# A change to a kernel

A Trainium2 kernel in raw Bass. Each change is traced through the code before it is run; then its result is given, and at the end why.

## The inputs

From the reference program:

~~~python
D_MODEL = 2048
BATCH = 1
SEQ = 512
DEPTH = 1
BLOCK = 128
ROPE_THETA = 10000.0
LN_EPS = 1e-5
A_HEADS = 16
A_KV_HEADS = 2
A_GROUP = A_HEADS // A_KV_HEADS
A_HEAD_DIM = 64
A_WINDOW = 128
A_WIDTH = A_HEADS * A_HEAD_DIM
A_KV_WIDTH = A_KV_HEADS * A_HEAD_DIM
B_PATTERNS = ((128, 1), (512, 4), (2048, 16))
B_N_GROUPS = len(B_PATTERNS)
B_HEADS_PER_GROUP = 4
B_HEAD_DIM = 128
B_GROUP_WIDTH = B_HEADS_PER_GROUP * B_HEAD_DIM
B_QKV_WIDTH = B_N_GROUPS * B_GROUP_WIDTH
B_OUT_WIDTH = B_GROUP_WIDTH
N_BRANCHES = 2
IN_SIZES = (A_WIDTH, A_KV_WIDTH, A_KV_WIDTH, A_WIDTH,
            B_QKV_WIDTH, B_QKV_WIDTH, B_QKV_WIDTH, B_OUT_WIDTH,
            D_MODEL, D_MODEL)
D_IN = sum(IN_SIZES)
IN_OFFSETS = tuple(int(o) for o in np.cumsum(IN_SIZES)[:-1])
DN_ALPHA = float((2 * DEPTH) ** 0.25)
DN_BETA = float((8 * DEPTH) ** -0.25)
kernel_name = "hybrid_swa_sink_dilated_gated_deepnorm"
_drawn_inputs = setup_inputs
def setup_inputs(seed: int = 0) -> dict:
    key = jax.random.key(seed)
    ks = jax.random.split(key, 10)
    x = jax.random.normal(ks[0], (BATCH, SEQ, D_MODEL), jnp.float32)
    positions = jnp.broadcast_to(jnp.arange(SEQ, dtype=jnp.int32)[None, :], (BATCH, SEQ))
    col_scale = np.concatenate([
        np.full((n,), DN_BETA if i in (2, 6) else 1.0, np.float32) for i, n in enumerate(IN_SIZES)])
    w_in = (jax.random.normal(ks[1], (DEPTH, D_MODEL, D_IN), jnp.float32)
            * (D_MODEL ** -0.5) * jnp.asarray(col_scale))
    b_gate = 0.01 * jax.random.normal(ks[2], (DEPTH, N_BRANCHES, D_MODEL), jnp.float32)
    sinks = 0.5 * jax.random.normal(ks[3], (DEPTH, A_HEADS), jnp.float32)
    w_pa = jax.random.normal(ks[4], (DEPTH, A_WIDTH, D_MODEL), jnp.float32) * (A_WIDTH ** -0.5) * DN_BETA
    w_pb = jax.random.normal(ks[5], (DEPTH, B_OUT_WIDTH, D_MODEL), jnp.float32) * (B_OUT_WIDTH ** -0.5) * DN_BETA
    w_out = jax.random.normal(ks[6], (DEPTH, D_MODEL, D_MODEL), jnp.float32) * (D_MODEL ** -0.5) * DN_BETA
    ln_g = 1.0 + 0.02 * jax.random.normal(ks[7], (DEPTH, D_MODEL), jnp.float32)
    ln_b = 0.02 * jax.random.normal(ks[8], (DEPTH, D_MODEL), jnp.float32)
    return {"x": x, "positions": positions, "w_in": w_in, "b_gate": b_gate, "sinks": sinks,
            "w_pa": w_pa, "w_pb": w_pb, "w_out": w_out, "ln_g": ln_g, "ln_b": ln_b}
def setup_inputs(seed=0):
    import zlib
    import numpy as np
    out = dict(_drawn_inputs(seed))
    spreads = {}
    factors = {'w_in': 3.684,
     'b_gate': 27.455,
     'sinks': 37.309,
     'w_pa': 5.534,
     'w_pb': 6.467,
     'w_out': 4.201,
     'ln_g': 7.989,
     'ln_b': 8.087}
    for name, (base, spread) in spreads.items():
        noise = np.random.default_rng([zlib.crc32(name.encode()), seed]).standard_normal(out[name].shape)
        drawn = base * np.exp(spread * noise) if base else spread * noise
        out[name] = __import__('jax').numpy.asarray(drawn.astype(out[name].dtype))
    for name, factor in factors.items():
        out[name] = (out[name] * factor).astype(out[name].dtype)
    return out
~~~

## The kernel

This version passes the check below. Parts that the changes do not touch are left out, as marked.

~~~python
from contextlib import ExitStack
import concourse.bass as bass
from concourse import mybir
F32 = mybir.dt.float32
F32R = mybir.dt.float32r
I32 = mybir.dt.int32
ALU = mybir.AluOpType
ACT = mybir.ActivationFunctionType
P = 128
SEQ = 512
D = 2048
NR = 4
KT = D // P
A_HEADS, A_KV, A_DH = 16, 2, 64
B_GROUPS, B_HEADS, B_DH = 3, 4, 128
A_WIDTH = A_HEADS * A_DH
KV_WIDTH = A_KV * A_DH
GW = B_HEADS * B_DH
QA = 0
KA = QA + A_WIDTH
GA = KA + 2 * KV_WIDTH
QB = GA + A_WIDTH
KB = QB + B_GROUPS * GW
VB = KB + B_GROUPS * GW
GB = VB + B_GROUPS * GW
MG = GB + GW
ALPHA = 2.0 ** 0.25
EPS = 1e-5
A_SCALE = A_DH ** -0.5
B_SCALE = B_DH ** -0.5
MASKED = -1.0e30
RING = 4
LOADS = 4
SLOT = 1024
PRO_JOBS = 12
A_ITERS, A_JOBS, A_UNITS = 4, 8, 8
B_JOBS, B_UNITS = 24, 4
M_ITERS, M_JOBS = 8, 12
O_ITERS, O_JOBS = 4, 8
WARM_UP = 40
AHEAD = 2
def job_a(i): return i * A_JOBS + PRO_JOBS
def job_b(h): return h * B_JOBS + (PRO_JOBS + A_ITERS * A_JOBS)
def job_m(n): return n * M_JOBS + (PRO_JOBS + A_ITERS * A_JOBS + B_HEADS * B_JOBS)
def job_o(n): return n * O_JOBS + (PRO_JOBS + A_ITERS * A_JOBS + B_HEADS * B_JOBS + M_ITERS * M_JOBS)
def fills_a(bank, i): return i
def fills_b(bank, h): return h * (3 if bank < 3 else 2) + fills_a(bank, A_ITERS)
def fills_m(bank, n): return n * 2 + fills_b(bank, B_HEADS)
def fills_o(bank, n): return n + fills_m(bank, M_ITERS)
def ropes_a(i, tile): return i * 2 + (1 + tile)
def ropes_b(h, tile): return h * 6 + (1 + 2 * A_ITERS + tile)
def unit_a(i): return i * A_UNITS
def unit_b(h): return h * B_UNITS + A_ITERS * A_UNITS
def stages(starts, usual, first=None):
    plan = {}
    for k, name in ((0, "normalise"), (2, "values"), (1, "turn_probs"), (3, "scores")):
        for u, start in enumerate(starts):
            late = (first if first and u == 0 else usual) + (0,)
            plan.setdefault(start + late[k], []).append((name, u))
    return plan
A_PLAN = stages([u * 3 for u in range(A_UNITS)], (2, 3, 5), (3, 5, 6))
B_PLAN = stages([1 + u * 5 for u in range(B_UNITS)], (3, 4, 7))
B_PLAN_MERGE = stages([u * 3 for u in range(B_UNITS)], (1, 2, 4))
def groups(spec, together=2):
    job = 0
    for g, (jobs, banks, *tail) in enumerate(spec):
        apart, last_banks = jobs - together, tail[0] if tail else banks
        blocks = [(q, bank, bank == banks[0], bank == banks[-1]) for q in range(apart) for bank in banks]
        blocks += [(q, bank, bank == last_banks[0], bank == last_banks[-1]) for bank in last_banks for q in range(apart, jobs)]
        for n, (q, bank, opens, _) in enumerate(blocks):
            yield job + q, g, q, bank, q == 0, q == jobs - 1, opens, n == 0 or blocks[n - 1][3]
        job += jobs
A_BLOCKS = list(groups([(8, (0, 1, 2, 3))]))
B_BLOCKS = list(groups([(8, (0, 1, 2)), (8, (3, 0, 1, 2), (0, 1, 2, 3)), (8, (0, 1, 2, 3))]))
ROPE_PLAN = {g + 1: (b[1], b[3]) for g, b in enumerate(B_BLOCKS) if b[5] and b[1] < 2 and b[3] < 3}
ROPE_PLAN_FIRST = {g + (2 if b[1] == 0 and b[3] < 2 else 1): (b[1], b[3])
                   for g, b in enumerate(B_BLOCKS) if b[5] and b[1] < 2 and b[3] < 3}
M_BLOCKS = list(groups([(4, (0, 1)), (4, (2, 3)), (2, (0, 1)), (2, (2, 3))], 1))
O_BLOCKS = list(groups([(8, (0, 1, 2, 3))], 1))
O_BLOCKS_LAST = list(groups([(8, (0, 1, 2, 3))], RING))
LN_SPLIT = (1024, 896, 896, 1408)
LN_FIRST = 1024
def build(nc, xT, x, pos, w_in, gate_bias, sinks, w_pa, w_pb, w_out, ln_g, ln_b, rope_rows, mask_a_in, mask_b_in, out):
    with ExitStack() as ctx:
        base = (nc.sbuf_base + 63) // 64 * 64
        fence = ctx.enter_context(nc.sbuf_tensor("arena", [P, (nc.sbuf_usable_end - base - 64) // 4], F32))
        del fence
        top = [base]
        def at(name, offset, shape, dt=F32):
            return nc.alloc_sbuf_tensor_at(name, shape, dt, offset=offset)
        def sb(name, shape, dt=F32):
            n = 4
            for s in shape[1:]:
                n *= s
            where, top[0] = top[0], top[0] + (n + 31) // 32 * 32
            assert top[0] <= nc.sbuf_usable_end
            return at(name, where, shape, dt)
        def sem(name):
            return ctx.enter_context(nc.semaphore(name))
# ... lines 100 to 102 left out
        og_at = top[0]
# ... lines 104 to 107 left out
        q_b, k_b = sb("q_b", [P, B_GROUPS, SEQ]), sb("k_b", [P, B_GROUPS, SEQ])
        branch_at = top[0]
        v_b = sb("v_b", [P, NR, B_GROUPS * B_DH])
        mask_b = sb("mask_b", [P, NR * SEQ + 2 * P])
        probs_b = sb("probs_b", [P, SEQ + 2 * P])
        gate_b = sb("gate_b", [P, SEQ])
        q_a = at("q_a", branch_at, [P, 2, SEQ])
        gate_a = at("gate_a", branch_at + 4096, [P, 2, SEQ])
        v_hi_a, v_lo_a = (at(n, branch_at + where, [P, 4, A_KV, P], F32R)
                          for n, where in (("v_hi_a", 8192), ("v_lo_a", 12288)))
        mask_a = at("mask_a", branch_at + 16384, [P, 2 * P])
        probsT_lo = at("probsT_lo", branch_at + 17408, [P, 4, P], F32R)
        probs_a = at("probs_a", shared_at + 6144, [P, 2, 2, 2 * P + 1])
        q_split = at("q_split", og_at + 8 * 2048, [P, 4, SEQ], F32R)
        k_hi_a, k_lo_a = (at(n, og_at + 4 * 12 * SEQ + 8 * 2048 + where, [P, A_KV, SEQ], F32R)
# ... lines 123 to 139 left out
        rope_col = sb("rope_col", [P, 2])
        gbias = sb("gbias", [P, 2 * KT])
        sink_row = sb("sink_row", [P, A_HEADS])
        sink_scaled, sink_now = sb("sink_scaled", [P, A_HEADS]), sb("sink_now", [P, 4])
        rowmax, negmax = sb("rowmax", [P, 2, 2]), sb("negmax", [P, 2, 2])
        denom, rdenom = sb("denom", [P, 2, 2]), sb("rdenom", [P, 2, 2])
        stats = sb("stats", [P, NR, O_ITERS, 6])
        variance, root, correction = sb("variance", [P, NR]), sb("root", [P, NR]), sb("correction", [P, NR])
        meanvar, rstd, shift = sb("meanvar", [P, NR, 2]), sb("rstd", [P, NR]), sb("shift", [P, NR])
        acc = [ctx.enter_context(nc.psum_tensor(f"acc{b}", [P, SEQ], F32)) for b in range(4)]
        ps_scores = ctx.enter_context(nc.psum_tensor("ps_scores", [P, 2 * SEQ], F32))
        ps_turn = ctx.enter_context(nc.psum_tensor("ps_turn", [P, SEQ], F32))
        ps_out = ctx.enter_context(nc.psum_tensor("ps_out", [P, SEQ], F32))
# ... lines 153 to 160 left out
        sink_step, sink_set = sem("sink_step"), sem("sink_set")
        swapped, rope_parts, rope_done = sem("swapped"), sem("rope_parts"), sem("rope_done")
        v_out, v_turned, v_hi_ready, v_a_ready = sem("v_out"), sem("v_turned"), sem("v_hi_ready"), sem("v_a_ready")
        k_split, q_hi_done, q_ready = sem("k_split"), sem("q_hi_done"), sem("q_ready")
        sig_ready, rows_copied = sem("sig_ready"), sem("rows_copied")
        masked_ready = sem("masked_ready")
        scores_ready, rowmax_ready, negmax_ready = sem("scores_ready"), sem("rowmax_ready"), sem("negmax_ready")
        probs_ready, probsT_psum, probsT_ready = sem("probs_ready"), sem("probsT_psum"), sem("probsT_ready")
        probsT_rest, recip_ready, normalised = sem("probsT_rest"), sem("recip_ready"), sem("normalised")
        out_psum, out_gated = sem("out_psum"), sem("out_gated")
# ... lines 171 to 183 left out
        def by_block(t):
            return t.rearrange("p (b r j) -> p r b j", b=4, r=NR)
        def by_residue(t):
            return t.rearrange("p (r b j) -> p r b j", b=4, r=NR)
        def twice(t):
            return t.rearrange("p b v (c d) -> p (b v) c d", c=2)
        def turned_v():
            return ps_turn.rearrange("p (n d) -> p n d", d=A_DH).unsqueeze(2).to_broadcast([P, 8, 2, A_DH])
        def swap_place(first, group, tile):
            if first and group == 0 and tile > 0:
                return q_a[:, tile - 1, :]
            return shifted_odd[:] if (3 * group + tile) % 2 else shifted[:]
# ... lines 196 to 198 left out
            def job(n, first, off, pieces):
                slot = off % RING
                loads = reversed(list(pieces(raw[:, slot, :])))
                if not first:
                    sp.wait_ge(lo_done, n + (off - RING + 1 - PRO_JOBS + 4))
                for dst, src in loads:
                    sp.dma_start(dst, src).then_inc(raw_in[slot], 16)
            def wait_split(n):
                m, part = divmod(n, 3)
                if part == 0:
                    sp.wait_ge(lo_done, m + 1)
                else:
                    sp.wait_ge(x_lo_done, 2 * m + part)
            def halves(dst, src):
                return [(dst[h:h + P // 2], src[h:h + P // 2]) for h in (0, P // 2)]
            def load_a(i, q):
                def pieces(t):
                    for half, col in enumerate((QA, GA)):
                        for k in range(2):
                            c = 512 * half + 256 * k
                            src = w_in_v[:, 2 * q + k, col:col + A_WIDTH].rearrange("p (v c) -> p v c", v=A_KV)
                            yield (t[:, c:c + 256].rearrange("p (v c) -> p v c", v=A_KV), src[:, :, bass.ds(i * P, P)])
                return pieces
# ... lines 222 to 246 left out
            def load_o(n, q):
                return lambda t: [part for k in range(2)
                                  for part in halves(t[:, 512 * k:512 * k + 512], w_out_v[:, 2 * q + k, bass.ds(n * 512, 512)])]
# ... lines 250 to 270 left out
            def iter_a(i, done):
                for q in range(done, A_JOBS):
                    job(job_a(i), False, q, load_a(i, q))
            def iter_b(h, first):
                for k in range(B_JOBS):
                    job(job_b(h), False, k, load_b(h, k // 8, k % 8))
                    if first and k == 15:
                        sp.wait_ge(og_ready, 2 * A_ITERS)
                        sp.dma_start(mask_b[:], mask_b_in).then_inc(mask_b_in_sem, 16)
            def iter_m(n):
                for k in range(M_JOBS):
                    g, q = ((0, k) if k < 4 else (1, k - 4) if k < 8 else (2, k - 8) if k < 10 else (3, k - 10))
                    job(job_m(n), False, k, load_m(n, g, q))
# ... lines 284 to 316 left out
        def _(pool):
            nc.gpsimd.memset(ident[:], 0.0).then_inc(ident_step, 1)
            pool.wait_ge(ident_step, 1)
            nc.gpsimd.affine_select(out=ident[:], in_=ident[:], compare_op=ALU.not_equal, fill=1.0, base=0,
                                    pattern=[[-1, P]], channel_multiplier=1).then_inc(ident_step, 1)
            def low(dst, slot, hi, n):
                pool.wait_ge(hi_done, n + 1)
                left, right = slice(0, SLOT // 2), slice(SLOT // 2, SLOT)
                nc.gpsimd.tensor_tensor(dst[:, left], raw[:, slot, left], hi[:, left].bitcast(F32), ALU.subtract)
                nc.gpsimd.tensor_tensor(dst[:, right], raw[:, slot, right], hi[:, right].bitcast(F32), ALU.subtract)\
                    .then_inc(lo_done, 1)
# ... lines 328 to 333 left out
            for r in range(NR):
                columns = z[:, r, LN_SPLIT[r]:D]
                pool.wait_ge(centred, r + 1)
                nc.gpsimd.tensor_tensor(columns, columns, g_row[:, LN_SPLIT[r]:D], ALU.mult).then_inc(finished, 1)
                pool.wait_ge(finished, 2 * r + 1)
                nc.gpsimd.tensor_tensor(columns, columns, b_row[:, LN_SPLIT[r]:D], ALU.add).then_inc(finished, 1)
        @block.scalar
        def _(act):
            def high(n, off):
                s = off % RING
                act.wait_ge(raw_in[s], n * (16 * LOADS // RING) +
                            (16 * LOADS * (off // RING + 1) - 16 * (LOADS - 1) * PRO_JOBS // RING))
                act.wait_ge(slot_used, n + (off - 2 * RING - RING + 1))
                nc.scalar.activation(w_hi[:, s, :], raw[:, s, :], ACT.Copy).then_inc(hi_done, 1)
            def exps_a(u, a):
                lo, buf = P if u % 4 == 0 else 0, u % 2
                act.wait_ge(negmax_ready, a + 1)
                for hh in range(2):
                    s = probs_a[:, buf, hh, lo:2 * P + 1]
                    e = nc.scalar.activation(s, s, ACT.Exp, bias=negmax[:, buf, hh:hh + 1], scale=A_SCALE,
                                             accum_out=denom[:, buf, hh:hh + 1])
                e.then_inc(probs_ready, 1)
            def exps_b(u, a):
                act.wait_ge(negmax_ready, a + 1)
                nc.scalar.activation(probs_b[:], probs_b[:], ACT.Exp, bias=negmax[:, u % 2, 0:1], scale=B_SCALE,
                                     accum_out=denom[:, u % 2, 0:1]).then_inc(probs_ready, 1)
            def normalise_b(u, a):
                act.wait_ge(recip_ready, a + 1)
                nc.scalar.activation(probs_b[:], probs_b[:], ACT.Copy, scale=rdenom[:, u % 2, 0:1]).then_inc(normalised, 1)
            def probs_out(kind, u, a):
                act.wait_ge(probsT_psum, a + 1)
                if kind == "b" or u:
                    act.wait_ge(out_psum, a)
                c = 2 if kind == "a" and u % 4 == 0 else 0
                dst = (probsT_hi if kind == "a" else probsT)[:, c:4, :]
                src = ps_turn[:, c * P:4 * P].rearrange("p (c q) -> p c q", q=P)
                nc.scalar.activation(dst, src, ACT.Copy).then_inc(probsT_ready, 1)
            def q_high(i):
                act.wait_ge(rope_done, ropes_a(i, 2))
                for hh in range(2):
                    rows = slice(A_DH * hh, A_DH * hh + A_DH)
                    nc.scalar.activation(q_split[rows, 2 + hh, :], q_a[rows, 1, :], ACT.Copy).then_inc(q_hi_done, 1)
            def attend(kind, plan, g, first_unit, i, between=None):
                if kind == "a" and g == 4:
                    q_high(i)
                for stage, u in plan.get(g, ()):
                    if stage == "scores":
                        if between:
                            between()
                        (exps_a if kind == "a" else exps_b)(u, first_unit + u)
                    if stage == "normalise" and kind == "b":
                        normalise_b(u, first_unit + u)
                    if stage == "turn_probs":
                        probs_out(kind, u, first_unit + u)
            for n in range(PRO_JOBS):
                m, part = divmod(n, 3)
                act.wait_ge(raw_in[n % RING], 16 * (n // RING + 1))
                k = 4 * m + 2 * (part - 1)
                dst = w_hi[:, m, :] if part == 0 else x_hi[:, k:k + 2, :].rearrange("p k c -> p (k c)")
                nc.scalar.activation(dst, raw[:, n % RING, :], ACT.Copy).then_inc(hi_done, 1)
            for off in range(AHEAD):
                high(job_a(0), off)
            def swap_halves(dst, src, half, done):
                if not (isinstance(done, int) and done == 0):
                    act.wait_ge(rope_done, done)
                for k in range(P // half):
                    last = nc.scalar.activation(dst[half * k:half * (k + 1), :],
                                                src[half * (k ^ 1):half * ((k ^ 1) + 1), :], ACT.Copy)
                last.then_inc(swapped, 1)
            low_half, high_half = slice(0, P // 2), slice(P // 2, P)
            def sines_a():
                act.wait_ge(table_arg, 2)
                for rows in (low_half, high_half):
                    c = nc.scalar.activation(cos_a[rows, :], rest_cos[low_half, :], ACT.Sin)
                c.then_inc(table_done, 1)
                for rows in (low_half, high_half):
                    c = nc.scalar.activation(sin_a[rows, :], rest_sin[low_half, :], ACT.Sin, scale=rope_col[low_half, 1:2])
                c.then_inc(table_done, 1)
            def sines_b():
                for rows in (low_half, high_half):
                    c = nc.scalar.activation(cos_b[rows, :], rest_cos[high_half, :], ACT.Sin)
                c.then_inc(table_done, 1)
                for rows, sign in ((low_half, -1.0), (high_half, 1.0)):
                    c = nc.scalar.activation(sin_b[rows, :], rest_sin[high_half, :], ACT.Sin, scale=sign)
                c.then_inc(table_done, 1)
            def iter_a(i, with_attention):
                for g, (job, _, _, bank, _, last, opens, _) in enumerate(A_BLOCKS):
                    if with_attention:
                        attend("a", A_PLAN, g, unit_a(i - 1), i - 1)
                    if not with_attention and g == 2:
                        act.wait_ge(kv_full, 2)
                        nc.scalar.activation(by_block(vT_a[:]), by_residue(ps_out[:]), ACT.Copy).then_inc(v_out, 1)
                        swap_halves(shifted[:], ps_scores[:, 0:SEQ], 32, 0)
# ... lines 427 to 441 left out
                            act.wait_ge(og_ready, i * 2 + (bank - 3))
                        nc.scalar.activation(by_block(gate_a[:, bank - 2, :]), by_residue(acc[bank][:]), ACT.Sigmoid)\
                            .then_inc(sig_ready, 1)
                    if opens:
                        high(job_a(i), job + AHEAD)
            def swap_first():
                act.wait_ge(full[0], fills_b(0, 0) + 1)
                swap_halves(shifted[:], acc[0][:], 64, ropes_b(0, 0))
            def iter_b(h, first):
                for g, (job, group, _, bank, _, last, opens, _) in enumerate(B_BLOCKS):
# ... lines 452 to 463 left out
                    if last and group == 1 and bank == 3:
                        act.wait_ge(full[3], fills_b(3, h) + 1)
                        act.wait_ge(og_ready, h + 2 * A_ITERS)
                        nc.scalar.activation(gate_b[:], acc[3][:], ACT.Sigmoid).then_inc(sig_ready, 1)
                    if last and group == 2:
                        act.wait_ge(full[bank], fills_b(bank, h) + (3 if bank < 3 else 2))
# ... lines 470 to 492 left out
            def merged_high(lo, hi, ready):
                act.wait_ge(merged_ready, ready)
                act.wait_ge(full[3], fills_m(3, M_ITERS - 1) + 1)
                nc.scalar.activation(x_hi[:, lo:hi, :], merged[:, lo:hi, :], ACT.Copy).then_inc(merged_hi_ready, 1)
            def iter_o(n, last_iter):
                for g, (job, _, _, bank, _, last, opens, _) in enumerate(O_BLOCKS):
                    if opens and not (last_iter and job + AHEAD >= O_JOBS):
                        high(job_o(n), job + AHEAD)
# ... lines 501 to 532 left out
        def _(dve):
            step = [0]
            def chain(instruction):
                step[0] += 1
                instruction.then_inc(table_step, 1)
                dve.wait_ge(table_step, step[0])
# ... lines 539 to 544 left out
            def reduce_angle(dst, src, unit, offset):
                chain(nc.vector.tensor_scalar(turns[:], src, 1.0 / (two_pi * unit), offset, ALU.mult, ALU.add))
                chain(nc.vector.tensor_scalar(turns[:], turns[:], magic, -magic, ALU.add, ALU.add))
                for k, c in enumerate((c1, c2, c3)):
                    chain(nc.vector.scalar_tensor_tensor(dst, turns[:], -c * unit, src if k == 0 else dst,
                                                         ALU.mult, ALU.add))
            def x_low(e):
                n = 3 * (e // 2) + 1 + e % 2
                dve.wait_ge(hi_done, n + 1)
                lo, hi = (t[:, 2 * e:2 * e + 2, :].rearrange("p k c -> p (k c)") for t in (x_lo, x_hi))
                nc.vector.tensor_tensor(lo, raw[:, n % RING, :], hi.bitcast(F32), ALU.subtract).then_inc(x_lo_done, 1)
            for e in range(8):
                x_low(e)
# ... lines 558 to 561 left out
            for rest, turn in ((rest_cos, 0.25), (rest_sin, 0.0)):
                reduce_angle(rest[:], angle[:], 1.0, turn)
                chain(nc.vector.tensor_scalar(rest[:], rest[:], two_pi * turn, -pi, ALU.add, ALU.max))
                nc.vector.tensor_scalar(rest[:], rest[:], pi, None, ALU.min).then_inc(table_arg, 1)
            dve.wait_ge(small_in, 48)
            nc.vector.tensor_scalar(sink_scaled[:], sink_row[:], 1.0 / A_SCALE, None, ALU.mult).then_inc(sink_step, 1)
            dve.wait_ge(sink_step, 1)
            dve.wait_ge(table_done, 2)
            def rope(dst, swapped_src, src, src_full, src_free, filled, done, branch, cos, sin):
                to_order, from_order = (by_block, by_residue) if branch == "a" else (lambda t: t, lambda t: t)
                dve.wait_ge(src_full, filled)
                dve.wait_ge(swapped, done + 1)
                nc.vector.tensor_tensor(to_order(dst), from_order(src), from_order(cos[:]), ALU.mult).then_inc(rope_parts, 1)
                nc.vector.tensor_tensor(swapped_src, swapped_src, sin[:], ALU.mult).then_inc(src_free, 1)
                dve.wait_ge(rope_parts, done + 1)
                dve.wait_ge(src_free, filled)
                nc.vector.tensor_tensor(to_order(dst), to_order(dst), from_order(swapped_src), ALU.add).then_inc(rope_done, 1)
            def mask_max_a(u, a):
                j, b, buf = *divmod(u, 4), u % 2
                lo = P if b == 0 else 0
                dve.wait_ge(scores_ready, a + 1)
                if u >= 2:
                    dve.wait_ge(probsT_psum, a - 1)
                nc.vector.tensor_copy(probs_a[:, buf, :, 2 * P:2 * P + 1], sink_now[:, 2 * j:2 * j + 2].unsqueeze(2))
                nc.vector.tensor_tensor(probs_a[:, buf, :, lo:2 * P], ps_scores[:].rearrange("p (h k) -> p h k", h=2)[:, :, lo:2 * P],
                                        mask_a[:, lo:2 * P].unsqueeze(1).to_broadcast([P, 2, 2 * P - lo]), ALU.add)\
                    .then_inc(masked_ready, 1)
                dve.wait_ge(masked_ready, a + 1)
                nc.vector.tensor_reduce(rowmax[:, buf, :], probs_a[:, buf, :, lo:2 * P + 1], mybir.AxisListType.X, ALU.max)\
                    .then_inc(rowmax_ready, 1)
                dve.wait_ge(rowmax_ready, a + 1)
                nc.vector.tensor_scalar(negmax[:, buf, :], rowmax[:, buf, :], -A_SCALE, None, ALU.mult)\
                    .then_inc(negmax_ready, 1)
            def mask_max_b(u, a):
                dve.wait_ge(scores_ready, a + 1)
                dve.wait_ge(probsT_psum, a)
                nc.vector.tensor_tensor(probs_b[:, 0:SEQ], ps_scores[:, 0:SEQ], mask_b[:, u * SEQ:(u + 1) * SEQ], ALU.add)
                nc.vector.tensor_tensor(probs_b[:, SEQ:SEQ + 2 * P], ps_scores[:, SEQ:SEQ + 2 * P],
                                        mask_b[:, NR * SEQ:NR * SEQ + 2 * P], ALU.add).then_inc(masked_ready, 1)
                dve.wait_ge(masked_ready, a + 1)
                nc.vector.tensor_reduce(rowmax[:, u % 2, 0:1], probs_b[:], mybir.AxisListType.X, ALU.max)\
                    .then_inc(rowmax_ready, 1)
                dve.wait_ge(rowmax_ready, a + 1)
                nc.vector.tensor_scalar(negmax[:, u % 2, 0:1], rowmax[:, u % 2, 0:1], -B_SCALE, None, ALU.mult)\
                    .then_inc(negmax_ready, 1)
            def normalise(kind, u, a):
                j = u % 2
                dve.wait_ge(probs_ready, a + 1)
                n = 2 if kind == "a" else 1
                nc.vector.reciprocal(rdenom[:, j, 0:n], denom[:, j, 0:n]).then_inc(recip_ready, 1)
                if kind == "b":
                    return
                dve.wait_ge(recip_ready, a + 1)
                for hh in range(n):
                    p = probs_a[:, j, hh, (P if u % 4 == 0 else 0):2 * P]
                    last = nc.vector.tensor_scalar(p, p, rdenom[:, j, hh:hh + 1], None, ALU.mult)
                last.then_inc(normalised, 1)
            def probs_rest(kind, u, a):
                if kind == "a":
                    c = 2 if u % 4 == 0 else 0
                    dve.wait_ge(probsT_ready, a + 1)
                    if u:
                        dve.wait_ge(out_psum, a)
                    nc.vector.tensor_tensor(probsT_lo[:, c:4, :], ps_turn[:, c * P:4 * P].rearrange("p (c q) -> p c q", q=P),
                                            probsT_hi[:, c:4, :].bitcast(F32), ALU.subtract).then_inc(probsT_rest, 1)
                else:
                    dve.wait_ge(probsT_psum, a + 1)
                    dve.wait_ge(out_psum, a)
                    nc.vector.tensor_copy(probsT[:, 4:6, :],
                                          ps_scores[:, SEQ + 2 * P:2 * SEQ].rearrange("p (c q) -> p c q", c=2))\
                        .then_inc(probsT_rest, 1)
            def split_gated(kind, gated, tile, done):
                hi, lo = (t[:, bass.ds(tile, 1), :].rearrange("p t s -> p (t s)") for t in (og_hi, og_lo))
                if kind == "a":
                    hi, lo, gated = by_residue(hi), by_residue(lo), by_block(gated)
                nc.vector.tensor_copy(hi, gated).then_inc(og_hi_ready, 1)
                dve.wait_ge(og_hi_ready, done + 1)
                nc.vector.tensor_tensor(lo, gated, hi.bitcast(F32), ALU.subtract).then_inc(og_ready, 1)
            def gate_out(kind, u, a, i):
                dve.wait_ge(out_psum, a + 1)
                j, b = divmod(u, 4)
                if kind == "a":
                    for hh in range(2):
                        g = gate_a[half[hh], j, b * P:(b + 1) * P]
                        last = nc.vector.tensor_tensor(g, ps_out[half[hh], hh * P:hh * P + P], g, ALU.mult)
                else:
                    g = gate_b[:, u * P:(u + 1) * P]
                    last = nc.vector.tensor_tensor(g, ps_out[:, 0:P], g, ALU.mult)
                last.then_inc(out_gated, 1)
                if kind == "a" and b == 3:
                    dve.wait_ge(out_gated, a + 1)
                    split_gated(kind, gate_a[:, j, :], i + A_ITERS * j, i * 2 + j)
                if kind == "b" and u == 3:
                    dve.wait_ge(out_gated, a + 1)
                    split_gated(kind, gate_b[:], i + 2 * A_ITERS, i + 2 * A_ITERS)
            def attend(kind, plan, g, first_unit, i):
                if kind == "a" and g == 0:
                    nc.vector.tensor_copy(sink_now[:], sink_scaled[:, bass.ds(i * 4, 4)]).then_inc(sink_set, 1)
                    dve.wait_ge(sink_set, i + 1)
                if kind == "b" and g == 0:
                    dve.wait_ge(mask_b_in_sem, 16)
                for stage, u in plan.get(g, ()):
                    a = first_unit + u
                    if stage == "scores":
                        (mask_max_a if kind == "a" else mask_max_b)(u, a)
                    elif stage == "normalise":
                        normalise(kind, u, a)
                    elif stage == "turn_probs":
                        probs_rest(kind, u, a)
                    elif stage == "values":
                        gate_out(kind, u, a, i)
                if kind == "a" and g == 7:
                    split_q(1, i * 2)
            def gate(dst, src, bank, done):
                dve.wait_ge(sig_ready, done + 1)
                nc.vector.tensor_tensor(dst, src, dst, ALU.mult).then_inc(free[bank], 1)
            dve.wait_ge(v_hi_ready, 1)
            nc.vector.tensor_tensor(twice(v_lo_a), turned_v(), twice(v_hi_a).bitcast(F32), ALU.subtract).then_inc(v_a_ready, 1)
# ... lines 680 to 682 left out
            for kv in range(A_KV):
                for hh in range(2):
                    nc.vector.tensor_copy(k_hi_a[half[hh], kv, :], k_rot[half[kv], :]).then_inc(k_split, 1)
            dve.wait_ge(k_split, 4)
            for kv in range(A_KV):
# ... lines 688 to 690 left out
            def split_q(j, done):
                dve.wait_ge(rope_done, done + 2 + j)
                if j == 0:
                    for hh in range(2):
                        nc.vector.tensor_copy(q_split[half[hh], hh, :], q_a[half[hh], 0, :]).then_inc(q_hi_done, 1)
                dve.wait_ge(q_hi_done, done * 2 + (2 * j + 2))
                for hh in range(2):
                    nc.vector.tensor_tensor(q_split[half[1 - hh], 2 * j + hh, :], q_a[half[hh], j, :],
                                            q_split[half[hh], 2 * j + hh, :].bitcast(F32), ALU.subtract).then_inc(q_ready, 1)
            def iter_a(i, with_attention):
                for g, (job, _, _, bank, _, last, opens, _) in enumerate(A_BLOCKS):
                    if with_attention:
                        attend("a", A_PLAN, g, unit_a(i - 1), i - 1)
                    if A_BLOCKS[g - 1][2:4] == (A_JOBS - 1, 0):
                        rope_q(i, 0)
                        if with_attention:
                            dve.wait_ge(scores_ready, unit_a(i) - A_UNITS // 2)
                        split_q(0, i * 2)
                    if A_BLOCKS[g - 1][2:4] == (A_JOBS - 1, 1):
                        if with_attention:
                            dve.wait_ge(scores_ready, unit_a(i))
                        rope_q(i, 1)
                    if last and bank >= 2:
                        gate(by_block(gate_a[:, bank - 2, :]), by_residue(acc[bank][:]), bank, i * 2 + (bank - 2))
            def rope_q(i, j):
                rope(q_a[:, j, :], (shifted, shifted_a)[j][:], acc[j][:], full[j], free[j], fills_a(j, i) + 1, ropes_a(i, j), "a", cos_a, sin_a)
            def iter_b(h, first):
                for g, (job, group, _, bank, _, last, opens, _) in enumerate(B_BLOCKS):
# ... lines 719 to 723 left out
                    if done_group < 2:
                        if not first and done_group == 0 and tile == 0:
                            dve.wait_ge(scores_ready, unit_b(h))
                        rope((q_b, k_b)[done_group][:, tile, :], swap_place(first, done_group, tile), acc[tile][:],
                             full[tile], free[tile], fills_b(tile, h) + (done_group + 1), ropes_b(h, 3 * done_group + tile), "b", cos_b, sin_b)
# ... lines 729 to 754 left out
            def merged_low(lo, hi, ready):
                dve.wait_ge(merged_hi_ready, ready)
                nc.vector.tensor_tensor(x_lo[:, lo:hi, :], merged[:, lo:hi, :], x_hi[:, lo:hi, :].bitcast(F32),
                                        ALU.subtract).then_inc(merged_lo_ready, 1)
# ... lines 759 to 837 left out
            def x_moving(k):
                return x_hi[:, k, :], x_lo[:, k, :]
# ... lines 840 to 849 left out
            def scores_b(u):
                q = slice(u * P, u * P + P)
                nc.tensor.matmul(ps_scores[:, 0:SEQ], q_b[:, 0, q], k_b[:, 0, :], start=True, stop=True)
                nc.tensor.matmul(ps_scores[:, SEQ:SEQ + P], q_b[:, 1, q], k_b[:, 1, q], start=True, stop=True)
                nc.tensor.matmul(ps_scores[:, SEQ + P:SEQ + 2 * P], q_b[:, 2, q], k_b[:, 2, q], start=True, stop=True)\
                    .then_inc(scores_ready, 1)
            def attend(kind, plan, g, first_unit, i):
                for stage, u in plan.get(g, ()):
                    a = first_unit + u
                    if stage == "scores":
                        if kind == "a":
                            if u % 4 == 0:
                                pe.wait_ge(q_ready, i * 4 + (u // 2 + 2))
                            if u:
                                pe.wait_ge(negmax_ready, a)
                            scores_a(u)
                        else:
                            if u == 0:
                                pe.wait_ge(rope_done, ropes_b(i, 6))
                            pe.wait_ge(negmax_ready, a)
                            pe.wait_ge(probsT_rest, a)
                            scores_b(u)
                    elif stage == "turn_probs":
                        pe.wait_ge(normalised, a + 1)
                        if kind == "b" or u:
                            pe.wait_ge(probsT_ready, a)
                            pe.wait_ge(probsT_rest, a)
                        if kind == "a":
                            for hh in range(2):
                                for kb in ((1,) if u % 4 == 0 else (0, 1)):
                                    c = (2 * kb + hh) * P
                                    last = nc.tensor.transpose(ps_turn[:, c:c + P], probs_a[:, u % 2, hh, kb * P:kb * P + P],
                                                               ident[:])
                        else:
                            for c in range(6):
                                dst = ps_turn[:, c * P:c * P + P] if c < 4 else ps_scores[:, (c + 2) * P:(c + 3) * P]
                                last = nc.tensor.transpose(dst, probs_b[:, c * P:c * P + P], ident[:])
                        last.then_inc(probsT_psum, 1)
                    elif stage == "values":
                        pe.wait_ge(probsT_ready, a + 1)
                        pe.wait_ge(probsT_rest, a + 1)
                        if kind == "b" or u:
                            pe.wait_ge(out_gated, a)
                        if kind == "a":
                            j, b = divmod(u, 4)
                            kbs = (1,) if b == 0 else (0, 1)
                            for kb in kbs:
                                for n, (v, p) in enumerate(((v_hi_a, probsT_hi), (v_hi_a, probsT_lo), (v_lo_a, probsT_hi))):
                                    last = nc.tensor.matmul(ps_out[:, 0:2 * P], v[:, b - 1 + kb, j, :],
                                                            p[:, 2 * kb:2 * kb + 2, :].rearrange("p c q -> p (c q)"),
                                                            start=kb == kbs[0] and n == 0, stop=kb == 1 and n == 2)
                        else:
                            if u == 0:
                                for bank in range(4):
                                    pe.wait_ge(free[bank], fills_b(bank, i + 1))
                            for c in range(6):
                                tile, grp = (c, 0) if c < 4 else (u, c - 3)
                                last = nc.tensor.matmul(ps_out[:, 0:P], v_b[:, tile, grp * P:grp * P + P], probsT[:, c, :],
                                                        start=c == 0, stop=c == 5)
                        last.then_inc(out_psum, 1)
# ... lines 910 to 923 left out
            def ready(n, off):
                pe.wait_ge(lo_done, n + (off + 1 - PRO_JOBS + 4))
# ... lines 926 to 1014 left out
def kernel(x, positions, w_in, b_gate, sinks, w_pa, w_pb, w_out, ln_g, ln_b):
# ... lines 1016 to 1019 left out
        np.asarray(a) for a in (x, positions, w_in, b_gate, sinks, w_pa, w_pb, w_out, ln_g, ln_b))
# ... lines 1021 to 1023 left out
                          np.where(p % 64 < 32, -1.0, 1.0)], axis=1).astype(np.float32)
    in_block = (4 * np.arange(32)[None, :] + np.arange(NR)[:, None]).reshape(-1)
    dist = in_block[:, None] - np.concatenate([in_block - P, in_block])[None, :]
    mask_a = np.where((dist >= 0) & (dist < 128), 0.0, MASKED).astype(np.float32)
    far = t.reshape(NR, P)[:, :, None] - t[None, None, :]
    near = np.where((far >= 0) & (far <= 128), 0.0, MASKED).transpose(1, 0, 2).reshape(P, NR * SEQ)
    step = p[:, None] - p[None, :]
    by4 = np.where(step >= 0, 0.0, MASKED)
    by16 = np.where((step >= 0) & (step % 4 == 0), 0.0, MASKED)
    mask_b = np.concatenate([near, by4, by16], axis=1).astype(np.float32)
    arrays = {
        "xT": np.ascontiguousarray(x[0].T[:, t]),
        "x": x[0],
# ... lines 1037 to 1044 left out
    args = [nc.dram_tensor(n, a.shape, mybir.dt.from_np(a.dtype), kind="ExternalInput").ap() for n, a in arrays.items()]
    out = nc.dram_tensor("out", (1, SEQ, D), F32, kind="ExternalOutput").ap()
# ... lines 1047 to 1050 left out
~~~

## The check

Each version is built for the chip and then run in the instruction-level simulator with its race detector on. The run must end, and the outputs must be finite and agree with the reference within bounds. A version can fail by a data race, a semaphore race, a deadlock, NaN or inf, wrong values, a read of memory that it has not written, or a refusal by the build. The simulator fills memory that was never written with NaN and refuses most reads of bytes that still belong to an earlier tile. The race detector takes semaphore waits and drains, with what follows from them, as order. Queue order serves between TensorE's matmuls and transposes, except in the row-tile case below; on another engine it does not order a compute instruction's write after an earlier compute instruction's read, whatever the distance. It also counts as data races, when nothing orders them, two engines on one PSUM bank and 32-partition quadrant, reads included; two matmuls from different row tiles of one tiling mode into one bank and quadrant; and two Pool instructions in which different Q7 cores both read or both write the same 16 partitions, the cores being counted from each operand's start partition. A wait on an engine's compute instruction covers its earlier compute instructions. Most reads of SBUF or PSUM bytes last written under another tensor's name are refused, padding included.

## Change 1, to the kernel above

~~~diff
--- before.py
+++ after.py
@@ -73,7 +73,7 @@
 A_BLOCKS = list(groups([(8, (0, 1, 2, 3))]))
 B_BLOCKS = list(groups([(8, (0, 1, 2)), (8, (3, 0, 1, 2), (0, 1, 2, 3)), (8, (0, 1, 2, 3))]))
 ROPE_PLAN = {g + 1: (b[1], b[3]) for g, b in enumerate(B_BLOCKS) if b[5] and b[1] < 2 and b[3] < 3}
-ROPE_PLAN_FIRST = {g + (2 if b[1] == 0 and b[3] < 2 else 1): (b[1], b[3])
+ROPE_PLAN_FIRST = {g + ((4, 3, 2)[b[3]] if b[1] == 0 else 1): (b[1], b[3])
                    for g, b in enumerate(B_BLOCKS) if b[5] and b[1] < 2 and b[3] < 3}
 M_BLOCKS = list(groups([(4, (0, 1)), (4, (2, 3)), (2, (0, 1)), (2, (2, 3))], 1))
 O_BLOCKS = list(groups([(8, (0, 1, 2, 3))], 1))
@@ -108,15 +108,15 @@
         q_b, k_b = sb("q_b", [P, B_GROUPS, SEQ]), sb("k_b", [P, B_GROUPS, SEQ])
         branch_at = top[0]
         v_b = sb("v_b", [P, NR, B_GROUPS * B_DH])
-        mask_b = sb("mask_b", [P, NR * SEQ + 2 * P])
+        mask_b = sb("mask_b", [P, NR, SEQ + 2 * P])
         probs_b = sb("probs_b", [P, SEQ + 2 * P])
-        gate_b = sb("gate_b", [P, SEQ])
+        gate_b = at("gate_b", og_at + 23 * 2048, [P, SEQ])
         q_a = at("q_a", branch_at, [P, 2, SEQ])
         gate_a = at("gate_a", branch_at + 4096, [P, 2, SEQ])
         v_hi_a, v_lo_a = (at(n, branch_at + where, [P, 4, A_KV, P], F32R)
                           for n, where in (("v_hi_a", 8192), ("v_lo_a", 12288)))
-        mask_a = at("mask_a", branch_at + 16384, [P, 2 * P])
-        probsT_lo = at("probsT_lo", branch_at + 17408, [P, 4, P], F32R)
+        mask_a = at("mask_a", branch_at + 16384, [P, 2 * P + 1])
+        probsT_lo = at("probsT_lo", branch_at + 17440, [P, 4, P], F32R)
         probs_a = at("probs_a", shared_at + 6144, [P, 2, 2, 2 * P + 1])
         q_split = at("q_split", og_at + 8 * 2048, [P, 4, SEQ], F32R)
         k_hi_a, k_lo_a = (at(n, og_at + 4 * 12 * SEQ + 8 * 2048 + where, [P, A_KV, SEQ], F32R)
@@ -140,8 +140,8 @@
         rope_col = sb("rope_col", [P, 2])
         gbias = sb("gbias", [P, 2 * KT])
         sink_row = sb("sink_row", [P, A_HEADS])
-        sink_scaled, sink_now = sb("sink_scaled", [P, A_HEADS]), sb("sink_now", [P, 4])
-        rowmax, negmax = sb("rowmax", [P, 2, 2]), sb("negmax", [P, 2, 2])
+        sink_scaled = sb("sink_scaled", [P, A_HEADS])
+        negmax = sb("negmax", [P, 2, 2])
         denom, rdenom = sb("denom", [P, 2, 2]), sb("rdenom", [P, 2, 2])
         stats = sb("stats", [P, NR, O_ITERS, 6])
         variance, root, correction = sb("variance", [P, NR]), sb("root", [P, NR]), sb("correction", [P, NR])
@@ -163,8 +163,7 @@
         v_out, v_turned, v_hi_ready, v_a_ready = sem("v_out"), sem("v_turned"), sem("v_hi_ready"), sem("v_a_ready")
         k_split, q_hi_done, q_ready = sem("k_split"), sem("q_hi_done"), sem("q_ready")
         sig_ready, rows_copied = sem("sig_ready"), sem("rows_copied")
-        masked_ready = sem("masked_ready")
-        scores_ready, rowmax_ready, negmax_ready = sem("scores_ready"), sem("rowmax_ready"), sem("negmax_ready")
+        scores_ready, scores_seen, negmax_ready = sem("scores_ready"), sem("scores_seen"), sem("negmax_ready")
         probs_ready, probsT_psum, probsT_ready = sem("probs_ready"), sem("probsT_psum"), sem("probsT_ready")
         probsT_rest, recip_ready, normalised = sem("probsT_rest"), sem("recip_ready"), sem("normalised")
         out_psum, out_gated = sem("out_psum"), sem("out_gated")
@@ -350,12 +349,12 @@
                 act.wait_ge(negmax_ready, a + 1)
                 for hh in range(2):
                     s = probs_a[:, buf, hh, lo:2 * P + 1]
-                    e = nc.scalar.activation(s, s, ACT.Exp, bias=negmax[:, buf, hh:hh + 1], scale=A_SCALE,
+                    e = nc.scalar.activation(s, s, ACT.Exp, bias=negmax[:, buf, hh:hh + 1], scale=-1.0,
                                              accum_out=denom[:, buf, hh:hh + 1])
                 e.then_inc(probs_ready, 1)
             def exps_b(u, a):
                 act.wait_ge(negmax_ready, a + 1)
-                nc.scalar.activation(probs_b[:], probs_b[:], ACT.Exp, bias=negmax[:, u % 2, 0:1], scale=B_SCALE,
+                nc.scalar.activation(probs_b[:], probs_b[:], ACT.Exp, bias=negmax[:, u % 2, 0:1], scale=-1.0,
                                      accum_out=denom[:, u % 2, 0:1]).then_inc(probs_ready, 1)
             def normalise_b(u, a):
                 act.wait_ge(recip_ready, a + 1)
@@ -374,8 +373,6 @@
                     rows = slice(A_DH * hh, A_DH * hh + A_DH)
                     nc.scalar.activation(q_split[rows, 2 + hh, :], q_a[rows, 1, :], ACT.Copy).then_inc(q_hi_done, 1)
             def attend(kind, plan, g, first_unit, i, between=None):
-                if kind == "a" and g == 4:
-                    q_high(i)
                 for stage, u in plan.get(g, ()):
                     if stage == "scores":
                         if between:
@@ -385,6 +382,8 @@
                         normalise_b(u, first_unit + u)
                     if stage == "turn_probs":
                         probs_out(kind, u, first_unit + u)
+                if kind == "a" and g == 9:
+                    q_high(i)
             for n in range(PRO_JOBS):
                 m, part = divmod(n, 3)
                 act.wait_ge(raw_in[n % RING], 16 * (n // RING + 1))
@@ -420,6 +419,8 @@
                 for g, (job, _, _, bank, _, last, opens, _) in enumerate(A_BLOCKS):
                     if with_attention:
                         attend("a", A_PLAN, g, unit_a(i - 1), i - 1)
+                    if with_attention and g == 5:
+                        high(job_a(i), 1 + AHEAD)
                     if not with_attention and g == 2:
                         act.wait_ge(kv_full, 2)
                         nc.scalar.activation(by_block(vT_a[:]), by_residue(ps_out[:]), ACT.Copy).then_inc(v_out, 1)
@@ -442,7 +443,7 @@
                             act.wait_ge(og_ready, i * 2 + (bank - 3))
                         nc.scalar.activation(by_block(gate_a[:, bank - 2, :]), by_residue(acc[bank][:]), ACT.Sigmoid)\
                             .then_inc(sig_ready, 1)
-                    if opens:
+                    if opens and not (with_attention and g == 4):
                         high(job_a(i), job + AHEAD)
             def swap_first():
                 act.wait_ge(full[0], fills_b(0, 0) + 1)
@@ -576,33 +577,23 @@
                 dve.wait_ge(rope_parts, done + 1)
                 dve.wait_ge(src_free, filled)
                 nc.vector.tensor_tensor(to_order(dst), to_order(dst), from_order(swapped_src), ALU.add).then_inc(rope_done, 1)
+            def masked(dst, scores, mask, scale, least):
+                return nc.vector.tensor_tensor_reduce(dst, scores, mask, -scale, -MASKED, ALU.add, ALU.min, least)
             def mask_max_a(u, a):
-                j, b, buf = *divmod(u, 4), u % 2
-                lo = P if b == 0 else 0
+                lo, buf = P if u % 4 == 0 else 0, u % 2
                 dve.wait_ge(scores_ready, a + 1)
                 if u >= 2:
                     dve.wait_ge(probsT_psum, a - 1)
-                nc.vector.tensor_copy(probs_a[:, buf, :, 2 * P:2 * P + 1], sink_now[:, 2 * j:2 * j + 2].unsqueeze(2))
-                nc.vector.tensor_tensor(probs_a[:, buf, :, lo:2 * P], ps_scores[:].rearrange("p (h k) -> p h k", h=2)[:, :, lo:2 * P],
-                                        mask_a[:, lo:2 * P].unsqueeze(1).to_broadcast([P, 2, 2 * P - lo]), ALU.add)\
-                    .then_inc(masked_ready, 1)
-                dve.wait_ge(masked_ready, a + 1)
-                nc.vector.tensor_reduce(rowmax[:, buf, :], probs_a[:, buf, :, lo:2 * P + 1], mybir.AxisListType.X, ALU.max)\
-                    .then_inc(rowmax_ready, 1)
-                dve.wait_ge(rowmax_ready, a + 1)
-                nc.vector.tensor_scalar(negmax[:, buf, :], rowmax[:, buf, :], -A_SCALE, None, ALU.mult)\
-                    .then_inc(negmax_ready, 1)
+                dve.sem_inc(scores_seen, 1)
+                for hh in range(2):
+                    last = masked(probs_a[:, buf, hh, lo:2 * P + 1], ps_scores[:, hh * SEQ + lo:hh * SEQ + 2 * P + 1],
+                                  mask_a[:, lo:2 * P + 1], A_SCALE, negmax[:, buf, hh:hh + 1])
+                last.then_inc(negmax_ready, 1)
             def mask_max_b(u, a):
                 dve.wait_ge(scores_ready, a + 1)
                 dve.wait_ge(probsT_psum, a)
-                nc.vector.tensor_tensor(probs_b[:, 0:SEQ], ps_scores[:, 0:SEQ], mask_b[:, u * SEQ:(u + 1) * SEQ], ALU.add)
-                nc.vector.tensor_tensor(probs_b[:, SEQ:SEQ + 2 * P], ps_scores[:, SEQ:SEQ + 2 * P],
-                                        mask_b[:, NR * SEQ:NR * SEQ + 2 * P], ALU.add).then_inc(masked_ready, 1)
-                dve.wait_ge(masked_ready, a + 1)
-                nc.vector.tensor_reduce(rowmax[:, u % 2, 0:1], probs_b[:], mybir.AxisListType.X, ALU.max)\
-                    .then_inc(rowmax_ready, 1)
-                dve.wait_ge(rowmax_ready, a + 1)
-                nc.vector.tensor_scalar(negmax[:, u % 2, 0:1], rowmax[:, u % 2, 0:1], -B_SCALE, None, ALU.mult)\
+                dve.sem_inc(scores_seen, 1)
+                masked(probs_b[:], ps_scores[:, 0:SEQ + 2 * P], mask_b[:, u, :], B_SCALE, negmax[:, u % 2, 0:1])\
                     .then_inc(negmax_ready, 1)
             def normalise(kind, u, a):
                 j = u % 2
@@ -648,16 +639,19 @@
                     g = gate_b[:, u * P:(u + 1) * P]
                     last = nc.vector.tensor_tensor(g, ps_out[:, 0:P], g, ALU.mult)
                 last.then_inc(out_gated, 1)
-                if kind == "a" and b == 3:
+                if kind == "a" and b == 3 and j == 1:
                     dve.wait_ge(out_gated, a + 1)
                     split_gated(kind, gate_a[:, j, :], i + A_ITERS * j, i * 2 + j)
                 if kind == "b" and u == 3:
                     dve.wait_ge(out_gated, a + 1)
                     split_gated(kind, gate_b[:], i + 2 * A_ITERS, i + 2 * A_ITERS)
+            def sinks_out(j, i):
+                nc.vector.tensor_copy(ps_scores.rearrange("p (h k) -> p h k", h=2)[:, :, 2 * P:2 * P + 1],
+                                      sink_scaled[:, bass.ds(i * 4 + 2 * j, 2)].unsqueeze(2)).then_inc(sink_set, 1)
+                dve.wait_ge(sink_set, i * 2 + (j + 1))
             def attend(kind, plan, g, first_unit, i):
-                if kind == "a" and g == 0:
-                    nc.vector.tensor_copy(sink_now[:], sink_scaled[:, bass.ds(i * 4, 4)]).then_inc(sink_set, 1)
-                    dve.wait_ge(sink_set, i + 1)
+                if kind == "a" and g in (0, 11):
+                    sinks_out(g // 11, i)
                 if kind == "b" and g == 0:
                     dve.wait_ge(mask_b_in_sem, 16)
                 for stage, u in plan.get(g, ()):
@@ -670,8 +664,10 @@
                         probs_rest(kind, u, a)
                     elif stage == "values":
                         gate_out(kind, u, a, i)
-                if kind == "a" and g == 7:
+                if kind == "a" and g == 10:
                     split_q(1, i * 2)
+                if kind == "a" and g == 15:
+                    split_gated(kind, gate_a[:, 0, :], i, i * 2)
             def gate(dst, src, bank, done):
                 dve.wait_ge(sig_ready, done + 1)
                 nc.vector.tensor_tensor(dst, src, dst, ALU.mult).then_inc(free[bank], 1)
@@ -1024,13 +1020,14 @@
                           np.where(p % 64 < 32, -1.0, 1.0)], axis=1).astype(np.float32)
     in_block = (4 * np.arange(32)[None, :] + np.arange(NR)[:, None]).reshape(-1)
     dist = in_block[:, None] - np.concatenate([in_block - P, in_block])[None, :]
-    mask_a = np.where((dist >= 0) & (dist < 128), 0.0, MASKED).astype(np.float32)
+    mask_a = np.where((dist >= 0) & (dist < 128), 0.0, MASKED)
+    mask_a = np.concatenate([mask_a, np.zeros((P, 1))], axis=1).astype(np.float32)
     far = t.reshape(NR, P)[:, :, None] - t[None, None, :]
-    near = np.where((far >= 0) & (far <= 128), 0.0, MASKED).transpose(1, 0, 2).reshape(P, NR * SEQ)
+    near = np.where((far >= 0) & (far <= 128), 0.0, MASKED)
     step = p[:, None] - p[None, :]
     by4 = np.where(step >= 0, 0.0, MASKED)
     by16 = np.where((step >= 0) & (step % 4 == 0), 0.0, MASKED)
-    mask_b = np.concatenate([near, by4, by16], axis=1).astype(np.float32)
+    mask_b = np.stack([np.concatenate([near[r], by4, by16], axis=1) for r in range(NR)], axis=1).astype(np.float32)
     arrays = {
         "xT": np.ascontiguousarray(x[0].T[:, t]),
         "x": x[0],
~~~

### Trace

1. The diff, hunk by hunk.
 - `ROPE_PLAN_FIRST`: the group 0 ropes of the first B iteration move later.
 - Layout: `mask_b` becomes [P,4,768], `gate_b` moves to `og_at + 23*2048`, `mask_a` becomes 257 wide, `probsT_lo` moves to +17440.
 - `sink_now` and `rowmax` go. Semaphores `masked_ready` and `rowmax_ready` go, `scores_seen` comes.
 - ACT: both Exps use scale -1.0; `q_high` moves from g 4 to the end of g 9; one `high` moves from g 4 to g 5.
 - DVE: fused `masked`; `sinks_out` writes columns 256 and 768 of `ps_scores`; `split_q(1)` moves from g 7 to g 10; the j=0 `split_gated` moves to g 15.
 - Host: `mask_a` gains a zero column, `mask_b` is stacked.
 - The TensorE block has no hunk.

2. Rope plan. B group 0 has 18 blocks, then bank 0 at 18,19, bank 1 at 20,21, bank 2 at 22,23. The last blocks are 19, 21, 23, so the ropes fall at 23, 24, 25 (before: 21, 23, 24). The keys stay distinct, since group 1 ends past 47. Group 1 refills banks 0, 1, 2 at blocks 25, 26, 27. The rope for bank 2 on DVE at 25 needs block 23 and a swap, neither behind block 27. No cycle is visible; the ACT swap lines of iter_b are left out.

3. Layout bytes. `v_b` takes 6144, `mask_b` 12288 (to 18432), `probs_b` 3072 (to 21504). The old end was 6144+9216+3072+2048 = 20480. Net growth is 1024 less 64 for the two small tensors. The total cannot be formed and the growth is small. `mask_a` ends at 16384+1028 = 17412, below 17440; `probsT_lo` ends at 19488, inside 21504.

4. Does `gate_b` collide in the og area? Tile 23 is the second half of `k_lo_a` during A. ACT writes it after `act.wait_ge(og_ready, h + 2 * A_ITERS)`, at least 8, which follows every A output, so the last scores_a has been read. In the B split, h=3 writes lo tile 11, the same bytes as `gate_b` if og_lo is the second 12 tiles. The subtraction is then elementwise in place with identical patterns, and `gated` was already copied to hi. This one is harmless.

5. Arithmetic of `masked`: taken as (scores+mask)*(-scale), min-reduced from 1e30. The minimum is -scale*max, which is negmax; Exp with scale -1 and that bias gives exp(scale*s - scale*max). Masked columns give about +1.25e29, so Exp gives 0. The sink column holds sink/A_SCALE with mask 0 and comes out as sink. One PSUM input and one SBUF input are legal for DVE. `near[r]` with by4, by16 stacked on axis 1 gives (P,4,768), same values as before. Numbers hold.

6. `q_high` at ACT g 9 waits `ropes_a(i,2)` = 2i+3, made by rope_q(i,1) in the preceding iteration. `split_q(1)` at DVE g 10 waits q_hi_done 4i+4, available after it. PE needs q_ready 4i+4 only for unit 4 at g 12. The `high` move keeps job order, and job 3 is first used at g 12. No deadlock.

7. `sinks_out(1)` at g 11: can it meet a TensorE write of `ps_scores`? A scores fall at g = 3u, so unit 3 at 9 and unit 4 at 12. DVE has waited for scores_ready of unit 3 at g 9, so that matmul is over. PE at g 12 first does turn_probs of unit 3, which waits `normalised, a + 1`. DVE's `normalise(3)` is at g 11, after `sinks_out` and its `dve.wait_ge(sink_set, ...)`. Hence sink write, normalise, turn_probs, scores(4) is a chain. Ordered.

8. `sinks_out(0)` at g 0: is there a similar chain? TensorE's plan at g 0 holds scores of unit 0. Its waits are `pe.wait_ge(q_ready, i * 4 + (u // 2 + 2))`, that is 4i+2, and since u is 0 no negmax wait. For i=0 the value is 2, produced by `split_q(0, 0)` at DVE g 26 of the preceding iteration. After it DVE still does rope_q(1) at 28, the gates at 29 and 31, and only then `sinks_out(0, 0)`. So q_ready gives PE no knowledge of the sink write.

9. The other direction: does DVE wait for scores(0) before the sink write? Before `sinks_out` the last DVE wait is the gate's sig_ready, which covers bank 3's block 31, older than scores(0). The scores_ready wait is in `mask_max_a(0)`, after `sinks_out`. `sink_set` is waited by DVE alone in printed lines, and no TensorE hunk adds a wait. PE's iter_a and scores_a bodies are left out, but they are unchanged. Putting block 0 before the attend would add free[0], a rope increment older still. For i=1 the pair is q_ready 6 against sink_set 3, for i=3 it is 14 against 7; the gap is the same each time.

10. Are the bytes shared? scores_a writes columns up to 255 of each half, by what mask_max_a reads; the sinks are columns 256 and 768. Bytes may be disjoint, yet `ps_scores` is two banks and each half receives both a matmul and the DVE write, all quadrants. The Trainium skill's PSUM page says TensorE write against VectorE write in one bank and quadrant collides even at disjoint columns, so semaphores must guard by bank. Previously `sink_now` was in SBUF and `mask_max_a` only read `ps_scores` after scores_ready. This is an unordered bank conflict, first met as the first A attention begins.

11. Deferred `split_gated` for j=0 at g 15: the `out_gated` wait is now only under j == 1. Unit 3's gate_out is at g 14 and writes gate_a columns 384 to 511. After it on DVE come probs_rest(4), waiting probsT_ready 5 and out_psum 4, and mask_max_a(5), waiting scores_ready 6 and probsT_psum 4 (for i=0). PE's turn_probs(4) waits normalised 5, issued before gate_out(3). None covers that write, unless `dve.sem_inc(scores_seen, 1)` acts as a drain, which is not shown. The vector page of the Trainium skill says the per-op DRAIN is no visibility fence, though an intervening op removed the stale reads measured. This is a second, weaker suspicion of the same class.

12. og_ready counts: j=0 at g 15 gives 2i+1, j=1 at g 26 gives 2i+2; order kept. `scores_seen` has no waiter, so it cannot block. Reuse of negmax and probs_a by unit u waits `probsT_psum, a - 1`, covering unit u-2's Exps. Fine.

13. Weighing: arithmetic, layout and counts hold. The g 0 sink write into both `ps_scores` banks has no order with scores_a(0) in either direction, on every schedule the happens-before record allows; it ranks first. The missing out_gated wait ranks behind it. The forecast is a data race on a PSUM bank between DVE and TensorE.

Verdict before the run: it fails with a data race (chance of passing: 14 in 100).

### Result

The version failed with a data race.

~~~text
PsumBankConflict: PSUM bank conflict (core 0): DVE WRITE(ps_scores) and the earlier PE WRITE(ps_scores) both use PSUM bank 4, partitions 0-31, and nothing orders them: the earlier instruction is PE instruction #334 and engine DVE is only synchronized with PE instructions through #332.
Prior Instruction I-4084 :  PE Matmult out=[dt.float32@ps_scores_set+128:[[1024, 128], [1, 128]]] in=[dt.float32r@k_lo_a_74_set:[[1024, 128], [1, 128]], dt.float32r@q_split_72_set:[[2048, 128], [1, 128]]] start_tensor_calc=False stop_tensor_calc=True tile_size=(128, 128) tile_position=(0, 0) 
Current Instruction I-2776 : DVE TensorCopy out=[dt.float32@ps_scores_set+256:[[1024, 128], [512, 2]]] in=[dt.float32@sink_scaled_98_set:R[DVE_tmp_2783][[16, 128], [1, 2]]]  update:S[sink_set]++1
~~~

## Trying a fix

Steps 8 to 10 found it: DVE I-2776 is the g 0 sink copy, PE #334 is unit 0's matmul, and DVE knows PE only through #332. `sinks_out` must first wait for `scores_ready`; `negmax_ready` then holds back unit 1. Step 11's missing `out_gated` wait is restored too.

~~~diff
--- before.py
+++ after.py
@@ -647,4 +647,5 @@
                     split_gated(kind, gate_b[:], i + 2 * A_ITERS, i + 2 * A_ITERS)
             def sinks_out(j, i):
+                dve.wait_ge(scores_ready, unit_a(i) + (3 * j + 1))
                 nc.vector.tensor_copy(ps_scores.rearrange("p (h k) -> p h k", h=2)[:, :, 2 * P:2 * P + 1],
                                       sink_scaled[:, bass.ds(i * 4 + 2 * j, 2)].unsqueeze(2)).then_inc(sink_set, 1)
@@ -668,4 +669,5 @@
                     split_q(1, i * 2)
                 if kind == "a" and g == 15:
+                    dve.wait_ge(out_gated, first_unit + 4)
                     split_gated(kind, gate_a[:, 0, :], i, i * 2)
             def gate(dst, src, bank, done):
~~~

The g 0 wait asks for the count that `mask_max_a(0)` needs next anyway, so it adds no cycle; at g 11 unit 3 has already been waited for. Unit 1's matmuls wait for `negmax_ready`, after the sink copy. `out_gated` has been issued up to `first_unit + 4` by g 14. The remaining risk is a fault hidden behind the first: the sink columns surviving later matmuls, the fused reduce, or left-out lines that meet the moved buffers. Chance of passing: 77 in 100.

The patched version passed the check.

The run confirms that the two waits suffice for this check; the patched version was not run on a chip. The patch cures the fault: the sink copy now follows unit 0's matmuls, and unit 1's matmuls follow the copy through their wait for `negmax_ready`. The `out_gated` wait was never run alone, so its need is not proven. "unit 0's matmul" is likely, since `scores_a` is left out.

## Why change 1 failed

Bytes do not decide the case. The check counts two engines in one PSUM bank and 32-partition quadrant as a race, and the PSUM page of the Trainium skill says that they collide even at disjoint columns.

Before the change the sinks went to SBUF `sink_now`, and `mask_max_a` touched `ps_scores` only after `scores_ready`. On a chip, accesses that overlap in time would bring error 1004, and the sink write may be dropped.

The trace in hindsight. The forecast was right. Steps 8 to 10 decided it: `q_ready` 4i+2 comes from before the g 0 copy, DVE waits for `scores_ready` only after it, and the banks are shared. Step 11's missing `out_gated` wait is not what the message reports; the patched version adds it together with the other wait, so the runs do not show whether the check would have refused its absence. Step 5's reading of `tensor_tensor_reduce` was assumed; the pass of the patched version supports it in the simulator. Step 10 inferred the column range with `scores_a` left out; the message's +128, width 128, supports it for one head. Step 2 left the unseen ACT swap lines open, and step 4's `og_lo` placement was a guess; the pass shows no fault from either.

To carry over. When a change lets another engine write a constant into spare columns of a matmul's PSUM bank, look for waits or drains that order that write both after the last access by another engine and before the next one, by bank and quadrant. Where TensorE waits on a semaphore, check whether it is incremented before or after the new write.
